# A change to a kernel

A Trainium2 kernel in raw Bass. Each change is traced through the code before it is run; then its result is given, and at the end why.

## The inputs

From the reference program:

~~~python
D_MODEL = 1024
BATCH = 1
SEQ = 1024
DEPTH = 1
GRID_W = 64
D_MIX = D_MODEL
D_CONV = D_MIX // 2
D_ATTN = D_MIX - D_CONV
HEAD_DIM = 64
N_HEADS = D_ATTN // HEAD_DIM
CONV_WIDTH = 31
NA_ROWS = 8
NA_COLS = 16
D_FF = -(-8 * D_MODEL // (3 * 256)) * 256
D_IN = 2 * D_CONV + 3 * D_ATTN
EPS = 1e-6
CHUNK = 64
POOL_WIDTH = D_MODEL // 2
POOL_WINDOWS = (2, 4, 8, 16)
N_POOL_GROUPS = len(POOL_WINDOWS)
POOL_GROUP = POOL_WIDTH // N_POOL_GROUPS
SB_WIDTH = D_MODEL - POOL_WIDTH
SB_HEAD_DIM = 64
SB_HEADS = SB_WIDTH // SB_HEAD_DIM
Q_BLOCK = 128
D_FF_2 = 4 * D_MODEL
PLE_DIM = 256
IN_WIDTH = POOL_WIDTH + 3 * SB_WIDTH
_drawn_inputs = setup_inputs
def setup_inputs(seed=0):
    out = dict(first_inputs(seed))
    for name, value in second_inputs(seed + 1).items():
        if name != "x":
            out[name + "_2"] = value
    return out
def setup_inputs(seed=0):
    import zlib
    import numpy as np
    out = dict(_drawn_inputs(seed))
    spreads = {}
    factors = {'norm1_g': 4.86,
     'q_norm_g': 8.0,
     'k_norm_g': 8.0,
     'rpb': 5.461,
     'dw_bias': 10.656,
     'conv_ln_g': 18.336,
     'conv_ln_b': 17.838,
     'norm2_g': 3.87,
     'pool_scale_2': 21.576,
     'g_ple_2': 19.654,
     'g_mix_pre_2': 8.0,
     'g_sb_2': 8.0,
     'g_mix_post_2': 8.0,
     'g_mlp_pre_2': 8.0,
     'g_mlp_post_2': 8.0}
    for name, (base, spread) in spreads.items():
        noise = np.random.default_rng([zlib.crc32(name.encode()), seed]).standard_normal(out[name].shape)
        drawn = base * np.exp(spread * noise) if base else spread * noise
        out[name] = __import__('jax').numpy.asarray(drawn.astype(out[name].dtype))
    for name, factor in factors.items():
        out[name] = (out[name] * factor).astype(out[name].dtype)
    return out
~~~

## The kernel

This version passes the check below. Parts that the changes do not touch are left out, as marked.

~~~python
import concourse.bass as bass
from concourse import mybir
from contextlib import ExitStack
T = 1024
D = 1024
P = 128
KD = D // P
H2 = T // 2
EPS = 1e-6
GRID_W, ROWS, NA_ROWS, NA_COLS = 64, 16, 8, 16
HEADS, DH = 8, 64
TAPS = 31
PADT = TAPS // 2
FF1, FF2 = 2816, 4096
G = 4
NG1, TAIL = FF1 // P // G, FF1 // P % G
NG2 = FF2 // P // G
MASKED = -1.0e30
WINDOWS = (2, 4, 8, 16)
U_GLU = 0
U_QKV = U_GLU + 8
U_OUT = U_QKV + 12
U_FF = U_OUT + 8
U_TAIL = U_FF + NG1 * 3 * G
U_POOL = U_TAIL + 2 * TAIL + 4
U_QKV2 = U_POOL + 4
U_OUT2 = U_QKV2 + 12
U_MLP = U_OUT2 + 8
U_PLEP = U_MLP + NG2 * 2 * G
U_PLEG = U_PLEP + 4
U_END = U_PLEG + 8
class Chain:
    def __init__(self, eng, sem):
        self.eng, self.sem, self.base, self.local, self.i, self.per = eng, sem, 0, 0, None, 0
    def __call__(self, ins):
        ins.then_inc(self.sem, 1)
        self.local += 1
        return self.local
    def wait(self, mark=None):
        mark = self.local if mark is None else mark
        value = self.base + mark
        self.eng.wait_ge(self.sem, value if self.i is None else self.i * self.per + value)
    def enter(self, i, per):
        self.base, self.local, self.i, self.per = self.base + self.local, 0, i, per
    def leave(self, turns):
        assert self.local == self.per, (self.local, self.per)
        self.base, self.local, self.i = self.base + turns * self.per, 0, None
def key_rows(rp):
    first = [min(max(r - NA_ROWS // 2, 0), ROWS - NA_ROWS) for r in (2 * rp, 2 * rp + 1)]
    return first[0], first[1] + NA_ROWS - first[0]
def sb_tiles():
    out = []
    for h in range(2):
        for half in range(2):
            for b in range(4 * half + 3, -1, -1):
                lo = max(0, b * P - half * H2)
                out.append((h, half, b, lo, H2 - lo))
    return out
GAINS = (("norm1", 8), ("norm2", 8), ("g_mix_pre", 8), ("g_mix_post", 8), ("g_mlp_pre", 8),
         ("g_mlp_post", 8), ("g_ple", 8), ("q_g", 1), ("k_g", 1), ("dw_bias", 4), ("ln_g", 4),
         ("ln_b", 4), ("pool_scale", 4), ("g_sb", 4))
def up32(n):
    return -(-n // 32) * 32
def gains_at():
    at, out = 0, {}
    for name, n in GAINS:
        out[name] = at
        at += n
    return out
def program(nc, x, w_glu, w_qkv, w_out, w_ff, w_ffd, w_tail, w_taild, gains, taps, rpb,
            p_t, w_in2, w_pool, w_out2, w_mlp, w_mlpd, w_plep, w_pleg, out):
    f32, f32r = mybir.dt.float32, mybir.dt.float32r
    ALU, ACT = mybir.AluOpType, mybir.ActivationFunctionType
    ctx = ExitStack()
    with ctx:
        base = 16512
        def at(name, shape, offset, dt=f32):
            return nc.alloc_sbuf_tensor_at(name, shape, dt, offset=base + offset)
        def sem(name):
            return ctx.enter_context(nc.semaphore(name))
        KB32 = 4 * KD * T
        X = at("residual", [P, KD, T], 0)
        INH = at("input_hi", [P, KD, T], KB32, f32r)
        INL = at("input_lo", [P, KD, T], 2 * KB32, f32r)
        QK0 = 3 * KB32
        R2 = 4 * KB32
        W0 = 5 * KB32
        RAW = at("weight_raw", [P, 2, 1024], W0)
        WH = at("weight_hi", [P, 2, 1024], W0 + 8192, f32r)
        WL = at("weight_lo", [P, 2, 1024], W0 + 16384, f32r)
        S0 = W0 + 24576
        RS = at("token_scale", [P, T], S0)
        SQ = at("squares", [P, T], S0 + 4096)
        TA = at("work_a", [P, T], S0 + 8192)
        TB = at("work_b", [P, T], S0 + 12288)
        TC = at("work_c", [P, T], S0 + 16384)
        C0 = S0 + 20480
        IDENT = at("identity", [P, P], C0)
        MEAN = at("mean_all", [P, P], C0 + 512)
        MEANH = at("mean_head", [P, P], C0 + 1024)
        NGAIN = gains.shape[1]
        GN = at("gains_sb", [P, NGAIN], C0 + 1536)
        TP = at("taps_sb", [P, 4, TAPS], C0 + 1536 + up32(4 * NGAIN))
        C1 = C0 + 1536 + up32(4 * NGAIN) + up32(16 * TAPS)
        EPSC = at("eps_col", [P, 2], C1)
        ZERO = at("zero_col", [P, 1], C1 + 64)
        GS = at("qk_gain", [P, 2], C1 + 32)
        UP = at("glu_padded", [P, 4, T + 2 * PADT], 0)
        UW = 4 * (T + 2 * PADT)
        U4 = up32(4 * UW)
        BT = [at(f"bias_table{i}", [P, 16, GRID_W], U4 + 4096 * i) for i in range(2)]
        BI = at("bias_inner", [P, 9, GRID_W], U4 + 8192)
        SB = [at(f"scores{i}", [P, 9 * GRID_W], U4 + 8192 + 2304 * (i + 1)) for i in range(2)]
        ST = at("softmax_stats", [P, 3, 16], U4 + 8192 + 3 * 2304)
        OC = [at(f"attn_out{c}", [P, T], up32(c * UW)) for c in range(4)]
        QH, QL, KH, KL = (at(n, [P, T], QK0 + 4096 * i, f32r)
                          for i, n in enumerate(("q_hi", "q_lo", "k_hi", "k_lo")))
        V = at("v_tokens", [P, 8, P], QK0 + 16384)
        PT = [at(f"probs_t{i}", [P, 5, P], QK0 + 20480 + 2560 * i) for i in range(2)]
        Y = at("conv_out", [P, 4, T], R2)
        NEG = at("masked_tile", [P, T], R2 + 16384)
        LT = [at(f"ln_work{c}", [P, T], R2 + 16384 + 4096 * c) for c in range(4)]
        HH = at("hidden_hi", [P, G, T], R2, f32r)
        HL = at("hidden_lo", [P, G, T], R2 + 16384, f32r)
        UB = at("pool_u", [P, 4, T], R2)
        OB = [at(f"sb_out{c}", [P, T], QK0 + 16384 + 4096 * c) for c in range(4)]
        V2 = at("v2_tokens", [P, 8, P], R2 + 16384)
        NTRI = at("minus_tri", [P, P], R2 + 20480)
        NONE = at("minus_ones", [P, P], R2 + 20992)
        NMASK = at("diag_masked", [P, P], R2 + 21504)
        KEEP = at("diag_keep", [P, P], R2 + 22016)
        WP = at("w_pool_sb", [P, 4, P], R2 + 22528)
        EX = [at(f"sb_e{i}", [P, H2], R2 + 24576 + 2048 * i) for i in range(2)]
        SP_ = [at(f"sb_softplus{i}", [P, H2], R2 + 28672 + 2048 * i) for i in range(2)]
        RUN = [at(f"sb_running{i}", [P, H2], o) for i, o in enumerate((S0 + 4096, R2 + 22528))]
        AW = [at("sb_weights0", [P, H2], S0 + 6144), TA[:, 0:H2]]
        MM = at("branch_out", [P, KD, T], QK0)
        PPH = at("ple_in_hi", [P, 2, T], 2 * KB32, f32r)
        PPL = at("ple_in_lo", [P, 2, T], 2 * KB32 + 8192, f32r)
        GL = at("gate_lo", [P, KD, T], QK0, f32r)
        EMB = at("embedding", [P, KD, T], KB32)
        GT = at("gate_out", [P, KD, T], R2)
        PPF = at("ple_in", [P, 2, T], 2 * KB32 + 16384)
        PS = ctx.enter_context(nc.psum_tensor("ps", [P, 8, H2], f32))
        def bank(b, n=2):
            return PS[:, b:b + n, :].rearrange("p b t -> p (b t)")
        names = """w_loaded0 w_loaded1 w_hi w_split unit_done bank_free consts_ready gains_in x_in0 x_in1 x_in2 x_in3
            split_hi split_lo sq_ready sq_added mean_done ln_exp scale_ready
            glu_sig qk_sq norm_sum qk_y0 qk_scaled qk_hi qk_lo v_tr v_ready
            neg_ready neg_out table_out bt_in0 bt_in1 bi_ready scores_done scores_max probs_done probs_scaled
            pt_done pt_sb pv_done head_done conv_out_done attn_out_done
            ln_in ln_mean ln_cent ln_sq ln_ssq ln_var ln_y0 ln_norm ln_silu mix_hi mix_lo
            aux_free ff_silu ff_h ff_hi ff_lo ff_acc
            act_chain dve_chain pool_chain
            sb_const sb_z sb_abs sb_lse sb_sp sb_cum sb_exp sb_pv sb_o sb_osq sb_osum
            sb_o0 sb_on pool_d pool_y pool_done q2_hi q2_lo v2_tr v2_ready pool_w_in
            post_sq post_y0 post_rs post_x
            ple_p_in ple_hi ple_lo ple_sig ple_out stored post_scaled x_first""".split()
        s = {n: sem(n) for n in names}
        block = ctx.enter_context(nc.Block())
        pool_, act_, dve_ = nc.gpsimd, nc.scalar, nc.vector
        g_of = gains_at()
        def g(name, k=0):
            return GN[:, g_of[name] + k:g_of[name] + k + 1]
        BD = nc.dram_tensor("bias_tables", [HEADS, P, 16 * GRID_W], f32).ap()
        N_TABLE_DMAS = 2 * (HEADS + NA_COLS - 1)
        @block.sync
        def _(sp):
            def load_unit(u, slot, src, width=1024):
                if not isinstance(u, int) or u >= 2:
                    sp.wait_ge(s["w_split"], u - 1)
                sp.dma_start(RAW[:, slot, 0:width], src).then_inc(s[f"w_loaded{slot}"], 16)
            def load_units(u0, w, n, width=1024):
                with sp.Fori(0, n // 2) as i:
                    for slot in range(2):
                        load_unit(i * 2 + u0 + slot, slot, w[bass.ds(i * 2 + slot, 1), :, :]
                                  .rearrange("u p n -> (u p) n"), width)
            sp.dma_start(GN[:], gains).then_inc(s["gains_in"], 16)
            sp.dma_start(TP[:], taps).then_inc(s["gains_in"], 16)
            load_unit(0, 0, w_glu[0])
            sp.dma_start(X[:, 0, :], x[:, 0, :]).then_inc(s["x_first"], 16)
            load_unit(1, 1, w_glu[1])
            sp.dma_start(X[:, 1, :], x[:, 1, :]).then_inc(s["x_in0"], 16)
# ... lines 184 to 215 left out
            for j in range(16):
                load_unit(U_POOL + j, j % 2, w_in2[j])
                if j == 1:
                    sp.wait_ge(s["unit_done"], U_POOL)
                    sp.dma_start(WP[:], w_pool).then_inc(s["pool_w_in"], 16)
            load_units(U_OUT2, w_out2, 8)
# ... lines 222 to 234 left out
            for k in range(KD):
                sp.wait_ge(s["ple_out"], k + 1)
                sp.dma_start(out[:, k, :], X[:, k, :]).then_inc(s["stored"], 16)
            sp.wait_ge(s["stored"], 16 * KD)
        @block.gpsimd
        def _(pool):
            pool_.memset(NEG[:], MASKED).then_inc(s["neg_ready"], 1)
            chain = Chain(pool, s["pool_chain"])
            chain(pool_.memset(EPSC[:, 0:1], EPS))
# ... lines 244 to 254 left out
            chain.wait()
            pool_.memset(EPSC[:, 1:2], EPS).then_inc(s["consts_ready"], 1)
            def split(u, slot, turn, width=1024):
                pool.wait_ge(s[f"w_loaded{slot}"], turn)
                if not isinstance(u, int) or u >= 2:
                    pool.wait_ge(s["unit_done"], u - 1)
                raw = RAW[:, slot, 0:width]
                pool_.tensor_tensor(WH[:, slot, 0:width], raw, ZERO[:].to_broadcast([P, width]), ALU.add).then_inc(s["w_hi"], 1)
                pool.wait_ge(s["w_hi"], u + 1)
                pool_.tensor_tensor(WL[:, slot, 0:width], raw, WH[:, slot, 0:width].bitcast(f32),
                                    ALU.subtract).then_inc(s["w_split"], 1)
            def splits(u0, n, width=1024):
                with pool.Fori(0, n // 2) as i:
                    for slot in range(2):
                        split(i * 2 + (u0 + slot), slot, i * 16 + 8 * u0 + 16, width)
# ... lines 270 to 272 left out
            splits(U_TAIL + 2 * TAIL, 4, TAIL * 256)
            pool.wait_ge(s["unit_done"], U_POOL)
            chain(pool_.memset(NTRI[:], -1.0))
            chain(pool_.memset(NMASK[:], 0.0))
            chain(pool_.memset(KEEP[:], 1.0))
            chain(pool_.memset(NONE[:], -1.0))
            chain.wait()
            chain(pool_.affine_select(out=NTRI[:], in_=NTRI[:], compare_op=ALU.is_ge, fill=0.0,
                                      base=0, pattern=[[-1, P]], channel_multiplier=1))
            chain(pool_.affine_select(out=NMASK[:], in_=NMASK[:], compare_op=ALU.is_ge, fill=MASKED,
                                      base=-1, pattern=[[1, P]], channel_multiplier=-1))
            chain(pool_.affine_select(out=KEEP[:], in_=KEEP[:], compare_op=ALU.is_ge, fill=0.0,
                                      base=-1, pattern=[[1, P]], channel_multiplier=-1))
            chain.wait()
            pool_.memset(EPSC[:, 1:2], EPS).then_inc(s["sb_const"], 1)
            splits(U_POOL, U_MLP + 2 - U_POOL)
            pool.wait_ge(s["scale_ready"], 4)
            for k in range(1, KD):
                pool_.tensor_tensor(MM[:, k, :], MM[:, k, :], RS[:], ALU.mult).then_inc(s["post_scaled"], 1)
            splits(U_MLP + 2, U_PLEP - U_MLP - 2)
            splits(U_PLEP, 4, 512)
            splits(U_PLEG, 2)
            def add_square(k):
                pool.wait_ge(s["sq_ready"], 6 * KD + k + 1)
                pool.wait_ge(s["sq_added"], 6 * KD + k)
                pool_.tensor_tensor(SQ[:], (TA, TB)[k % 2][:], SQ[:] if k else ZERO[:].to_broadcast([P, T]),
                                    ALU.add).then_inc(s["sq_added"], 1)
            pool.wait_ge(s["mean_done"], 6)
            for k in range(KD - 2):
                add_square(k)
# ... lines 303 to 308 left out
        def _(pe):
            mm = nc.tensor.matmul
            def unit(u, slot, b, kc=8, nc_=1, inh=INH, inl=INL, k_ready=None):
                pe.wait_ge(s["w_split"], u + 1)
                for k in range(kc):
                    if k_ready:
                        k_ready(k)
                    last = chunk(slot, b, k, kc, nc_, inh, inl)
                last.then_inc(s["unit_done"], 1)
            def chunk(slot, b, k, kc=8, nc_=1, inh=INH, inl=INL):
                n = P * nc_
                for step, (w, a) in enumerate(((WH, inh), (WH, inl), (WL, inh))):
                    for c in range(nc_):
                        for h in range(2):
                            last = mm(PS[:, b + 2 * c + h, :],
                                      w[:, slot, k * n + P * c:k * n + P * (c + 1)],
                                      a[:, k, h * H2:(h + 1) * H2],
                                      start=(k == 0 and step == 0),
                                      stop=(k == kc - 1 and step == 2))
                return last
            def first_two(u, k_ready, inh=INH, inl=INL):
                order = [(j, k) for k in range(6) for j in range(2)] + [(0, 6), (0, 7), (1, 6), (1, 7)]
                for j, k in order:
                    if k == 0:
                        pe.wait_ge(s["w_split"], u + j + 1)
                    if j == 0:
                        k_ready(k)
                    last = chunk(j, 2 * j, k, inh=inh, inl=inl)
                    if k == KD - 1:
                        last.then_inc(s["unit_done"], 1)
            def mean(mat, src, b, signal):
                for h in range(2):
                    last = mm(PS[:, b + h, :], mat[:], src[:, h * H2:(h + 1) * H2], start=True, stop=True)
                last.then_inc(s[signal], 1)
            def inputs(hi0, lo0):
                def ready(k):
                    pe.wait_ge(s["split_hi"], hi0 + k + 1)
                    pe.wait_ge(s["split_lo"], lo0 + k + 1)
                return ready
# ... lines 348 to 368 left out
                def head_sum(j):
                    def at_chunk(k):
                        if k == 3 - 2 * j:
                            pe.wait_ge(s["qk_sq"], 2 * c + j + 1)
                            if c == 3 and j:
                                pe.wait_ge(s["ln_cent"], 4)
                            if c and j:
                                pe.wait_ge(s["attn_out_done"], c)
                            elif c:
                                pe.wait_ge(s["pt_sb"], 16 * c)
                            mean(MEANH, (SQ, TC)[j], 4 + 2 * j, "norm_sum")
                    return at_chunk
# ... lines 381 to 401 left out
                def turn(n):
                    _, nk = key_rows(n % 8)
                    pe.wait_ge(s["probs_scaled"], 16 * c + n + 1)
                    if n:
                        pe.wait_ge(s["pt_sb"], 16 * c + n)
                    else:
                        pe.wait_ge(s["v_ready"], c + 1)
                    for b in range(5 if nk == 9 else 4):
                        w = P if b < 4 else GRID_W
                        last = nc.tensor.transpose(PS[0:w, 4 + b // 4, (b % 4) * P:(b % 4 + 1) * P],
                                                   SB[n % 2][:, b * P:b * P + w], IDENT[:])
                    last.then_inc(s["pt_done"], 1)
                def values(n):
                    h, rp = n // 8, n % 8
                    ks, nk = key_rows(rp)
                    pe.wait_ge(s["pt_sb"], 16 * c + n + 1)
                    nb = 5 if nk == 9 else 4
                    for b in range(nb):
                        w = P if b < 4 else GRID_W
                        last = mm(PS[DH * h:DH * (h + 1), 6 + rp // 4, (rp % 4) * P:(rp % 4 + 1) * P],
                                  V[0:w, ks // 2 + b, DH * h:DH * (h + 1)], PT[n % 2][0:w, b, :],
                                  start=(b == 0), stop=(b == nb - 1), skip_group_check=True)
                    last.then_inc(s["pv_done"], 1)
# ... lines 425 to 454 left out
                def mix_ready(k):
                    pe.wait_ge(s["mix_hi"], k + 1)
                    pe.wait_ge(s["mix_lo"], k + 1)
                unit(u, j % 2, 2 * (j % 4), k_ready=mix_ready if j == 0 else None)
            def scale_sum(squares):
                pe.wait_ge(s["sq_added"], squares)
                mean(MEAN, SQ, 6, "mean_done")
            def scale_left(n):
                pe.wait_ge(s["scale_ready"], n)
# ... lines 464 to 485 left out
                    def hidden(k):
                        pe.wait_ge(s["ff_hi"], i * n_h + (split0 + k + 1))
                        pe.wait_ge(s["ff_lo"], i * n_h + (split0 + k + 1))
# ... lines 489 to 495 left out
            first_two(U_POOL, inputs(2 * KD, 2 * KD))
            pe.wait_ge(s["bank_free"], U_POOL)
            scale_sum(3 * KD)
            for j in range(2, 4):
# ... lines 500 to 503 left out
            def pool_product(j):
                pe.wait_ge(s["pool_d"], j + 1)
                b = 4 + 2 * (j % 2)
                for h in range(2):
                    last = mm(PS[:, b + h, :], WP[:, j, :], UB[:, j, h * H2:(h + 1) * H2], start=True, stop=True)
                last.then_inc(s["pool_y"], 1)
            pe.wait_ge(s["sb_const"], 1)
            tile = 0
            for c in range(4):
# ... lines 513 to 516 left out
                for j in range(3):
                    pe.wait_ge(s["bank_free"], u + j - 1)
                    unit(u + j, (u + j) % 2, 2 * ((u + j) % 2))
                    if c == 0 and j < 2:
                        pe.wait_ge(s["bank_free"], U_QKV2)
                        for m in (2 * j, 2 * j + 1):
                            if j:
# ... lines 524 to 538 left out
                def z_tile(n):
                    h, half, b, lo, w = tiles[n]
                    r = DH * h
                    if n >= 4:
                        pe.wait_ge(s["sb_exp"], c * len(tiles) + n - 3)
                    for q, k_, step in ((QH, KH, 0), (QL, KH, 1), (QH, KL, 2)):
                        last = mm(PS[:, n % 4, lo:], k_[r:r + DH, b * P:(b + 1) * P],
                                  q[r:r + DH, half * H2 + lo:(half + 1) * H2],
                                  start=(step == 0), stop=(step == 2), skip_group_check=True)
                    last.then_inc(s["sb_z"], 1)
                def cum_tile(n):
                    h, half, b, lo, w = tiles[n]
                    diag = b * P >= half * H2
                    pe.wait_ge(s["sb_sp"], c * len(tiles) + n + 1)
                    if diag:
                        mm(PS[:, n % 4, lo:lo + P], IDENT[:], NMASK[:], start=False, stop=False,
                           skip_group_check=True)
                    if b < 4 * half + 3:
                        mm(PS[:, n % 4, lo:], NONE[:], RUN[n % 2][:, lo:], start=False, stop=False,
                           skip_group_check=True)
                    mm(PS[:, n % 4, lo:], NTRI[:], SP_[n % 2][:, lo:], start=False, stop=True,
                       skip_group_check=True).then_inc(s["sb_cum"], 1)
                def pv_tile(n):
                    h, half, b, lo, w = tiles[n]
                    pe.wait_ge(s["sb_exp"], c * len(tiles) + n + 1)
                    if n == 0:
                        pe.wait_ge(s["v2_ready"], c + 1)
                        if c:
                            pe.wait_ge(s["sb_on"], c)
                    mm(PS[DH * h:DH * (h + 1), 6 + half, lo:], V2[:, b, DH * h:DH * (h + 1)],
                       AW[n % 2][:, lo:], start=(b == 4 * half + 3), stop=(b == 0),
                       skip_group_check=True).then_inc(s["sb_pv"], 1)
                z_tile(0)
                z_tile(1)
# ... lines 573 to 583 left out
            def mix_ready(k):
                if k == 2:
                    pe.wait_ge(s["sb_osq"], 4)
                    mean(MEANH, TA, 4, "sb_osum")
                pe.wait_ge(s["mix_hi"], 8 + k + 1)
                pe.wait_ge(s["mix_lo"], 8 + k + 1)
            pe.wait_ge(s["sb_exp"], tile)
            first_two(U_OUT2, mix_ready)
            for j in range(2, 8):
# ... lines 593 to 597 left out
                unit(u, j % 2, 2 * (j % 4))
            pe.wait_ge(s["bank_free"], U_MLP)
            scale_sum(4 * KD)
            ff_group(0, U_MLP, G, 1, NG1 * G + TAIL, first=True, ready=inputs(3 * KD, 3 * KD), scale=5)
            with pe.Fori(1, NG2) as i:
                ff_group(i, U_MLP, G, 1, NG1 * G + TAIL)
            for m in range(4):
# ... lines 605 to 612 left out
                def p_ready(k):
                    pe.wait_ge(s["ple_hi"], k + 1)
                    pe.wait_ge(s["ple_lo"], k + 1)
                unit(u, m % 2, b, kc=2, nc_=2, inh=PPH, inl=PPL,
                     k_ready=p_ready if m == 0 else None)
# ... lines 618 to 627 left out
        def _(act):
            chain = Chain(act, s["act_chain"])
            copy = lambda out, in_, scale=1.0: act_.activation(out, in_, ACT.Copy, scale=scale)
            lnexp = "natural_log_exp_and_others"
            sq_count = [0]
            def square(src, dst):
                n = sq_count[0]
                if n >= 2:
                    act.wait_ge(s["sq_added"], n - 1)
                act_.activation(dst, src, ACT.Square).then_inc(s["sq_ready"], 1)
                sq_count[0] += 1
            def first_guess(ps, dst, wait, value, signal, scale=1.0):
                act.wait_ge(s[wait], value)
                act_.preload_act_table_set(lnexp)
                chain(act_.activation(dst, ps, ACT.Ln, bias=EPSC[:, 0:1], scale=scale))
                chain.wait()
                act_.activation(dst, dst, ACT.Exp, scale=-0.5).then_inc(s[signal], 1)
            def hi(k, src, gain):
                act_.activation(INH[:, k, :], src, ACT.Identity, scale=gain).then_inc(s["split_hi"], 1)
            act.wait_ge(s["gains_in"], 32)
            act.wait_ge(s["consts_ready"], 1)
            for k in range(KD):
                act.wait_ge(s[f"x_in{k // 2}" if k else "x_first"], 16)
                hi(k, X[:, k, :], g("norm1", k))
                square(X[:, k, :], (TA, TB)[k % 2][:])
# ... lines 653 to 676 left out
            for c in range(4):
                act.wait_ge(s["bank_free"], 2 * c + 1)
                act_.activation(TB[:], TA[:], ACT.Sigmoid).then_inc(s["glu_sig"], 1)
                if c == 1:
                    bias_windows()
            MIX = [Y[:, c, :] for c in range(4)] + [OC[c][:] for c in range(4)]
            def mix_hi(k, src):
                copy(INH[:, k, :], src).then_inc(s["mix_hi"], 1)
            for c in range(4):
                def head_square(j):
                    act.wait_ge(s["bank_free"], U_QKV + 3 * c + j + 1)
                    if j and c:
                        act.wait_ge(s["v_tr"], c)
                    act_.activation((SQ, TC)[j][:], (TA, TB)[j][:], ACT.Square).then_inc(s["qk_sq"], 1)
                def head_hi(j):
                    act.wait_ge(s["qk_scaled"], 2 * c + j + 1)
                    if j == 0 and c:
                        act.wait_ge(s["scores_done"], 16 * c)
                    copy((QH, KH)[j][:], (TA, TB)[j][:]).then_inc(s["qk_hi"], 1)
# ... lines 696 to 712 left out
                    def exps(m):
                        wm = key_rows(m % 8)[1] * GRID_W
                        act.wait_ge(s["scores_max"], 16 * c + m + 1)
                        act_.activation(SB[m % 2][:, 0:wm], SB[m % 2][:, 0:wm], ACT.Exp, scale=-1.0,
                                        bias=ST[:, 0, m:m + 1], accum_out=ST[:, 1, m:m + 1])\
                            .then_inc(s["probs_done"], 1)
# ... lines 719 to 757 left out
            def ff_hi(i, u0, n_h, up, h0):
                for n in range(n_h):
                    act.wait_ge(s["bank_free"], i * (up * G + G) + (u0 + up * n + 1))
                    if up == 2:
                        act_.activation(TB[:], TA[:], ACT.Silu).then_inc(s["ff_silu"], 1)
                    else:
                        act_.activation(TB[:], TA[:], ACT.Square).then_inc(s["ff_silu"], 1)
                    if up == 2:
                        act.wait_ge(s["ff_h"], i * n_h + (h0 + n + 1))
# ... lines 767 to 775 left out
            def two_chunks(u0, name):
                for m in range(4):
                    act.wait_ge(s["bank_free"], u0 + m + 1)
                    for k in (2 * m, 2 * m + 1):
                        hi(k, X[:, k, :], g(name, k))
                    for k in (2 * m, 2 * m + 1):
                        square(X[:, k, :], (TA, TB)[k % 2][:])
# ... lines 783 to 787 left out
            for c in range(4):
                for j in range(2):
                    act.wait_ge(s["bank_free"], U_QKV2 + 3 * c + j + 1)
                    if c:
                        act.wait_ge(s["sb_z"], c * len(tiles))
                    copy((QH, KH)[j][:], (TA, TB)[j][:]).then_inc(s["q2_hi"], 1)
                act.wait_ge(s["v2_tr"], c + 1)
                if c:
                    act.wait_ge(s["sb_pv"], c * len(tiles))
                copy(V2[:, :, :].rearrange("p b d -> p (b d)"), bank(4)).then_inc(s["v2_ready"], 1)
                def lse(n):
                    h, half, b, lo, w = tiles[n]
                    act.wait_ge(s["sb_z"], c * len(tiles) + n + 1)
                    if n >= 2:
                        act.wait_ge(s["sb_sp"], c * len(tiles) + n - 1)
                    e = EX[n % 2][:, lo:]
                    chain(act_.activation(e, PS[:, n % 4, lo:], ACT.Abs))
                    chain.wait()
                    chain(act_.activation(e, e, ACT.Exp, scale=-1.0))
                    chain.wait()
                    act_.activation(e, e, ACT.Ln, bias=1.0).then_inc(s["sb_lse"], 1)
                lse(0)
                for n in range(len(tiles)):
                    h, half, b, lo, w = tiles[n]
                    if n + 1 < len(tiles):
                        lse(n + 1)
                    act.wait_ge(s["sb_cum"], c * len(tiles) + n + 1)
                    if n >= 2:
                        act.wait_ge(s["sb_pv"], c * len(tiles) + n - 1)
                    act_.activation(AW[n % 2][:, lo:], PS[:, n % 4, lo:], ACT.Exp).then_inc(s["sb_exp"], 1)
                    if c == 3 and n % 3 == 0 and n < 21:
                        if n == 0:
                            act.wait_ge(s["unit_done"], U_OUT2)
                            act.wait_ge(s["pool_done"], 4)
                            act.wait_ge(s["sb_on"], 3)
                        mix_hi(n // 3, MIX2[n // 3])
                act.wait_ge(s["sb_pv"], (c + 1) * len(tiles))
                chain(copy(OB[c][:], bank(6)))
                chain.wait()
                act_.activation(TA[:], OB[c][:], ACT.Square).then_inc(s["sb_osq"], 1)
                first_guess(bank(4), TB[:], "sb_osum", c + 1, "sb_o0")
            act.wait_ge(s["sb_on"], 4)
            mix_hi(7, OB[3][:])
            for k in range(KD):
                act.wait_ge(s["bank_free"], U_OUT2 + k + 1)
                square(MM[:, k, :], (TA, TB)[k % 2][:])
            first_guess(bank(6), RS[:], "mean_done", 4, "ln_exp")
# ... lines 835 to 839 left out
            with act.Fori(0, NG2) as i:
                ff_hi(i, U_MLP, G, 1, NG1 * G + TAIL)
            act.wait_ge(s["ple_p_in"], 16)
            for k in range(2):
                copy(PPH[:, k, :], PPF[:, k, :]).then_inc(s["ple_hi"], 1)
            for m in range(4):
                act.wait_ge(s["bank_free"], U_PLEP - 4 + m + 1)
                for k in (2 * m, 2 * m + 1):
                    square(MM[:, k, :], (TA, TB)[k % 2][:])
            def embedding(m):
                act.wait_ge(s["unit_done"], U_PLEP + m + 1)
                chain(copy(EMB[:, 2 * m, :], bank((0, 0, 4, 0)[m])))
                copy(EMB[:, 2 * m + 1, :], bank((2, 2, 6, 2)[m])).then_inc(s["bank_free"], 1)
# ... lines 853 to 864 left out
            def gate(k):
                act.wait_ge(s["unit_done"], U_PLEG + k + 1)
                act_.activation(GT[:, k, :], bank(2 * (k % 3)), ACT.Sigmoid).then_inc(s["bank_free"], 1)
# ... lines 868 to 873 left out
        def _(dve):
# ... lines 875 to 877 left out
            def add_square():
                n = added[0]
                dve.wait_ge(s["sq_ready"], n + 1)
                if n % KD:
                    dve.wait_ge(s["sq_added"], n)
                t = (TA, TB)[n % 2]
                if n % KD == 0:
                    dve_.tensor_copy(SQ[:], t[:]).then_inc(s["sq_added"], 1)
                else:
                    tt(SQ[:], SQ[:], t[:], ALU.add).then_inc(s["sq_added"], 1)
                added[0] += 1
            def refine(ps, y0, scale=1.0):
                chain(stt(ps, ps, EPS / scale, y0, ALU.add, ALU.mult))
                chain.wait()
                chain(stt(ps, ps, -0.5 * scale, y0, ALU.mult, ALU.mult))
                chain.wait()
                return stt(y0, ps, 1.5, y0, ALU.add, ALU.mult)
            def lo(k, src, gain=1.0):
                stt(INL[:, k, :], src, gain, INH[:, k, :].bitcast(f32), ALU.mult, ALU.subtract)\
                    .then_inc(s["split_lo"], 1)
            def scale_from(n):
                dve.wait_ge(s["ln_exp"], n)
                refine(bank(6), RS[:]).then_inc(s["scale_ready"], 1)
                dve.wait_ge(s["scale_ready"], n)
# ... lines 902 to 942 left out
            MIX = [Y[:, c, :] for c in range(4)] + [OC[c][:] for c in range(4)]
            def mix_lo(k, src, n0):
                dve.wait_ge(s["mix_hi"], n0 + k + 1)
                tt(INL[:, k, :], src, INH[:, k, :].bitcast(f32), ALU.subtract).then_inc(s["mix_lo"], 1)
# ... lines 947 to 950 left out
                def evac(j, t):
                    dve.wait_ge(s["unit_done"], u + j + 1)
                    tt(t[:], bank(2 * ((u + j) % 2)), RS[:], ALU.mult).then_inc(s["bank_free"], 1)
                    dve.wait_ge(s["bank_free"], u + j + 1)
                def head_refine(j):
                    dve.wait_ge(s["qk_y0"], 2 * c + j + 1)
                    chain(refine(bank(4 + 2 * j), (SQ, TC)[j][:]))
                def head_scale(j):
                    t = (TA, TB)[j]
                    chain.wait()
                    stt(t[:], t[:], GS[:, j:j + 1], (SQ, TC)[j][:], ALU.mult, ALU.mult).then_inc(s["qk_scaled"], 1)
                def head_lo(j):
                    dve.wait_ge(s["qk_hi"], 2 * c + j + 1)
                    tt((QL, KL)[j][:], (TA, TB)[j][:], (QH, KH)[j][:].bitcast(f32), ALU.subtract)\
                        .then_inc(s["qk_lo"], 1)
                def probs(m):
                    w = key_rows(m % 8)[1] * GRID_W
                    dve.wait_ge(s["probs_done"], 16 * c + m + 1)
                    chain(dve_.reciprocal(ST[:, 2, m:m + 1], ST[:, 1, m:m + 1]))
                    chain.wait()
                    ts(SB[m % 2][:, 0:w], SB[m % 2][:, 0:w], ST[:, 2, m:m + 1], None, ALU.mult)\
                        .then_inc(s["probs_scaled"], 1)
# ... lines 973 to 1088 left out
            def tail_lo(m):
                if m:
                    add_square()
                for k in (2 * m, 2 * m + 1):
                    dve.wait_ge(s["split_hi"], 2 * KD + k + 1)
                    lo(k, X[:, k, :], g("g_mix_pre", k))
                add_square()
# ... lines 1096 to 1105 left out
            def pool_in(j):
                dve.wait_ge(s["unit_done"], U_POOL + j + 1)
                tt(UB[:, j, :], bank(2 * (j % 4)), RS[:], ALU.mult).then_inc(s["bank_free"], 1)
                dve.wait_ge(s["bank_free"], U_POOL + j + 1)
            def pooled(j):
                w = WINDOWS[j]
# ... lines 1112 to 1120 left out
                chain.wait()
                stt(UB[:, j, :], src, 1.0 / w, UB[:, j, :], ALU.mult, ALU.subtract).then_inc(s["pool_d"], 1)
                dve.wait_ge(s["pool_d"], j + 1)
            def pool_out(j):
                dve.wait_ge(s["pool_y"], j + 1)
                ts(UB[:, j, :], bank(4 + 2 * (j % 2)), g("pool_scale", j), None, ALU.mult).then_inc(s["pool_done"], 1)
# ... lines 1127 to 1136 left out
            for c in range(4):
                u = U_QKV2 + 3 * c
                def evac2(j, t):
                    dve.wait_ge(s["unit_done"], u + j + 1)
                    stt(t[:], bank(2 * ((u + j) % 2)), DH ** -0.5 if j == 0 else 1.0, RS[:],
                        ALU.mult, ALU.mult).then_inc(s["bank_free"], 1)
                    dve.wait_ge(s["bank_free"], u + j + 1)
# ... lines 1144 to 1147 left out
                        .then_inc(s["q2_lo"], 1)
                    if c == 0:
                        pool_out(2 * j)
                        pool_out(2 * j + 1)
                evac2(2, TC)
                dve.wait_ge(s["q2_lo"], 2 * c + 2)
                for n in range(len(tiles)):
                    h, half, b, l0, w = tiles[n]
                    N = c * len(tiles) + n
                    sp_ = SP_[n % 2]
                    dve.wait_ge(s["sb_lse"], N + 1)
                    if n >= 2:
                        dve.wait_ge(s["sb_cum"], N - 1)
                    if b < 4 * half + 3:
                        top, pl = tiles[n - 1][2] == 4 * half + 3, tiles[n - 1][3]
                        before = SP_[(n - 1) % 2][:, pl:]
                        run, run0 = RUN[n % 2], RUN[(n - 1) % 2]
                        if pl > l0:
                            chain(dve_.memset(run[:, l0:pl], 0.0))
                        if top:
                            chain(dve_.tensor_copy(run[:, pl:], before))
                        else:
                            chain(tt(run[:, pl:], run0[:, pl:], before, ALU.add))
                        chain.wait()
                    softplus = stt(sp_[:, l0:], PS[:, n % 4, l0:], 0.0, EX[n % 2][:, l0:], ALU.max, ALU.add)
                    if b * P >= half * H2:
                        chain(softplus)
                        chain.wait()
                        softplus = tt(sp_[:, l0:l0 + P], sp_[:, l0:l0 + P], KEEP[:], ALU.mult)
                    softplus.then_inc(s["sb_sp"], 1)
                    dve.wait_ge(s["sb_sp"], N + 1)
                    if c == 3 and n % 3 == 2 and n < 21:
                        mix_lo(n // 3, MIX2[n // 3], 8)
                dve.wait_ge(s["sb_o0"], c + 1)
                chain(refine(bank(4), TB[:]))
                chain.wait()
                stt(OB[c][:], OB[c][:], g("g_sb", c), TB[:], ALU.mult, ALU.mult).then_inc(s["sb_on"], 1)
                dve.wait_ge(s["sb_on"], c + 1)
            mix_lo(7, OB[3][:], 8)
            dve.wait_ge(s["mix_lo"], 16)
            for k in range(KD):
                dve.wait_ge(s["unit_done"], U_OUT2 + k + 1)
                dve_.tensor_copy(MM[:, k, :], bank(2 * (k % 4))).then_inc(s["bank_free"], 1)
                if k:
                    add_square()
            add_square()
            scale_from(4)
            for k in range(KD):
                if k == 0:
                    chain(tt(MM[:, 0, :], MM[:, 0, :], RS[:], ALU.mult))
                    chain.wait()
                else:
                    dve.wait_ge(s["post_scaled"], k)
                stt(X[:, k, :], MM[:, k, :], g("g_mix_post", k), X[:, k, :], ALU.mult, ALU.add)\
                    .then_inc(s["post_x"], 1)
# ... lines 1203 to 1214 left out
            with dve.Fori(1, NG2 - 1) as i:
                dve.wait_ge(s["bank_free"], i * (2 * G) + U_MLP)
                dve.wait_ge(s["ff_acc"], i * 4 + 4 * (NG1 + 1))
                ff_lo(i, U_MLP, G, 1, h0, MM)
            def p_and_squares(m):
                if m == 0:
                    for k in range(2):
                        dve.wait_ge(s["ple_hi"], k + 1)
                        tt(PPL[:, k, :], PPF[:, k, :], PPH[:, k, :].bitcast(f32), ALU.subtract)\
                            .then_inc(s["ple_lo"], 1)
                add_square()
                if m:
                    add_square()
            dve.wait_ge(s["bank_free"], (NG2 - 1) * (2 * G) + U_MLP)
            dve.wait_ge(s["ff_acc"], (NG2 - 1) * 4 + 4 * (NG1 + 1))
            ff_lo(NG2 - 1, U_MLP, G, 1, h0, MM, beside=p_and_squares)
            add_square()
            scale_from(6)
            for k in range(KD):
                chain(stt(MM[:, k, :], MM[:, k, :], g("g_mlp_post", k), RS[:], ALU.mult, ALU.mult))
                chain.wait()
                tt(X[:, k, :], X[:, k, :], MM[:, k, :], ALU.add).then_inc(s["post_x"], 1)
                dve.wait_ge(s["post_x"], KD + k + 1)
                if k:
# ... lines 1239 to 1253 left out
def units(w, k_chunks, cols):
    k, n = w.shape
    w = w.reshape(k // (P * k_chunks), k_chunks, P, n // cols, cols)
    return w.transpose(0, 3, 2, 1, 4).reshape(-1, P, k_chunks * cols)
def columns(*vectors):
    import numpy as np
    return np.concatenate([v.reshape(-1, P).T for v in vectors], axis=1)
def kernel(x, norm1_g, w_in, q_norm_g, k_norm_g, rpb, dw_kernel, dw_bias, conv_ln_g, conv_ln_b, w_out,
# ... lines 1262 to 1267 left out
    def interleave(*ws):
        return np.stack(ws, axis=1).reshape(-1, *ws[0].shape[1:])
    def chunks(a):
        return a.T.reshape(-1, P, T).transpose(1, 0, 2)
# ... lines 1272 to 1301 left out
    for name, a in arrays.items():
        arrays[name] = a = np.ascontiguousarray(a)
        aps[name] = nc.dram_tensor(name, a.shape, mybir.dt.from_np(a.dtype), kind="ExternalInput").ap()
    aps["out"] = nc.dram_tensor("out", (P, KD, T), mybir.dt.float32, kind="ExternalOutput").ap()
# ... lines 1306 to 1310 left out
~~~

## The check

Each version is built for the chip and then run in the instruction-level simulator with its race detector on. The run must end, and the outputs must be finite and agree with the reference within bounds. A version can fail by a data race, a semaphore race, a deadlock, NaN or inf, wrong values, a read of memory that it has not written, or a refusal by the build. The simulator fills memory that was never written with NaN and refuses most reads of bytes that still belong to an earlier tile.

## Change 1, to the kernel above

~~~diff
--- before.py
+++ after.py
@@ -56,6 +56,8 @@
                 lo = max(0, b * P - half * H2)
                 out.append((h, half, b, lo, H2 - lo))
     return out
+def runs_to(tiles, n):
+    return sum(b != 4 * half + 3 for _, half, b, _, _ in tiles[:n + 1])
 GAINS = (("norm1", 8), ("norm2", 8), ("g_mix_pre", 8), ("g_mix_post", 8), ("g_mlp_pre", 8),
          ("g_mlp_post", 8), ("g_ple", 8), ("q_g", 1), ("k_g", 1), ("dw_bias", 4), ("ln_g", 4),
          ("ln_b", 4), ("pool_scale", 4), ("g_sb", 4))
@@ -131,7 +133,9 @@
         KEEP = at("diag_keep", [P, P], R2 + 22016)
         WP = at("w_pool_sb", [P, 4, P], R2 + 22528)
         EX = [at(f"sb_e{i}", [P, H2], R2 + 24576 + 2048 * i) for i in range(2)]
-        SP_ = [at(f"sb_softplus{i}", [P, H2], R2 + 28672 + 2048 * i) for i in range(2)]
+        SPH = [at(f"sb_softplus_hi{i}", [P, H2], R2 + 28672 + 2048 * i, f32r) for i in range(2)]
+        SPL = [at(f"sb_softplus_lo{i}", [P, H2], S0 + 12288 + 2048 * i, f32r) for i in range(2)]
+        NTRIR = at("minus_tri_r", [P, P], C1 + 96, f32r)
         RUN = [at(f"sb_running{i}", [P, H2], o) for i, o in enumerate((S0 + 4096, R2 + 22528))]
         AW = [at("sb_weights0", [P, H2], S0 + 6144), TA[:, 0:H2]]
         MM = at("branch_out", [P, KD, T], QK0)
@@ -155,11 +159,12 @@
             sb_const sb_z sb_abs sb_lse sb_sp sb_cum sb_exp sb_pv sb_o sb_osq sb_osum
             sb_o0 sb_on pool_d pool_y pool_done q2_hi q2_lo v2_tr v2_ready pool_w_in
             post_sq post_y0 post_rs post_x
-            ple_p_in ple_hi ple_lo ple_sig ple_out stored post_scaled x_first""".split()
+            ple_p_in ple_hi ple_lo ple_sig ple_out stored post_scaled x_first sb_soft sb_run""".split()
         s = {n: sem(n) for n in names}
         block = ctx.enter_context(nc.Block())
         pool_, act_, dve_ = nc.gpsimd, nc.scalar, nc.vector
         g_of = gains_at()
+        RUNS = runs_to(sb_tiles(), len(sb_tiles()))
         def g(name, k=0):
             return GN[:, g_of[name] + k:g_of[name] + k + 1]
         BD = nc.dram_tensor("bias_tables", [HEADS, P, 16 * GRID_W], f32).ap()
@@ -284,8 +289,31 @@
             chain(pool_.affine_select(out=KEEP[:], in_=KEEP[:], compare_op=ALU.is_ge, fill=0.0,
                                       base=-1, pattern=[[1, P]], channel_multiplier=-1))
             chain.wait()
-            pool_.memset(EPSC[:, 1:2], EPS).then_inc(s["sb_const"], 1)
-            splits(U_POOL, U_MLP + 2 - U_POOL)
+            pool_.tensor_tensor(NTRIR[:], NTRI[:], ZERO[:].to_broadcast([P, P]), ALU.add).then_inc(s["sb_const"], 1)
+            splits(U_POOL, U_QKV2 - U_POOL)
+            tiles = sb_tiles()
+            for c in range(4):
+                u = U_QKV2 + 3 * c
+                for v in range(u if c == 0 else u + 2, min(u + 5, U_OUT2 + 2)):
+                    split(v, v % 2, 8 * (v - v % 2) + 16)
+                for n, (h, half, b, l0, w) in enumerate(tiles):
+                    if b == 4 * half + 3:
+                        continue
+                    N = c * len(tiles) + n
+                    pool.wait_ge(s["sb_soft"], N)
+                    if n >= 2:
+                        pool.wait_ge(s["sb_cum"], N - 1)
+                    top, pl = tiles[n - 1][2] == 4 * half + 3, tiles[n - 1][3]
+                    before = EX[(n - 1) % 2][:, pl:]
+                    run, run0 = RUN[n % 2], RUN[(n - 1) % 2]
+                    if pl > l0:
+                        chain(pool_.memset(run[:, l0:pl], 0.0))
+                    if not top:
+                        pool.wait_ge(s["sb_run"], c * RUNS + runs_to(tiles, n - 1))
+                    chain.wait()
+                    pool_.tensor_tensor(run[:, pl:], ZERO[:].to_broadcast([P, H2 - pl]) if top else run0[:, pl:],
+                                        before, ALU.add).then_inc(s["sb_run"], 1)
+            splits(U_OUT2 + 2, U_MLP - U_OUT2)
             pool.wait_ge(s["scale_ready"], 4)
             for k in range(1, KD):
                 pool_.tensor_tensor(MM[:, k, :], MM[:, k, :], RS[:], ALU.mult).then_inc(s["post_scaled"], 1)
@@ -549,14 +577,17 @@
                 def cum_tile(n):
                     h, half, b, lo, w = tiles[n]
                     diag = b * P >= half * H2
-                    pe.wait_ge(s["sb_sp"], c * len(tiles) + n + 1)
                     if diag:
                         mm(PS[:, n % 4, lo:lo + P], IDENT[:], NMASK[:], start=False, stop=False,
                            skip_group_check=True)
                     if b < 4 * half + 3:
+                        pe.wait_ge(s["sb_run"], c * RUNS + runs_to(tiles, n))
                         mm(PS[:, n % 4, lo:], NONE[:], RUN[n % 2][:, lo:], start=False, stop=False,
                            skip_group_check=True)
-                    mm(PS[:, n % 4, lo:], NTRI[:], SP_[n % 2][:, lo:], start=False, stop=True,
+                    pe.wait_ge(s["sb_sp"], c * len(tiles) + n + 1)
+                    mm(PS[:, n % 4, lo:], NTRIR[:], SPH[n % 2][:, lo:], start=False, stop=False,
+                       skip_group_check=True)
+                    mm(PS[:, n % 4, lo:], NTRIR[:], SPL[n % 2][:, lo:], start=False, stop=True,
                        skip_group_check=True).then_inc(s["sb_cum"], 1)
                 def pv_tile(n):
                     h, half, b, lo, w = tiles[n]
@@ -637,8 +668,8 @@
                 act_.activation(dst, src, ACT.Square).then_inc(s["sq_ready"], 1)
                 sq_count[0] += 1
             def first_guess(ps, dst, wait, value, signal, scale=1.0):
+                act_.preload_act_table_set(lnexp)
                 act.wait_ge(s[wait], value)
-                act_.preload_act_table_set(lnexp)
                 chain(act_.activation(dst, ps, ACT.Ln, bias=EPSC[:, 0:1], scale=scale))
                 chain.wait()
                 act_.activation(dst, dst, ACT.Exp, scale=-0.5).then_inc(s[signal], 1)
@@ -800,6 +831,7 @@
                     act.wait_ge(s["sb_z"], c * len(tiles) + n + 1)
                     if n >= 2:
                         act.wait_ge(s["sb_sp"], c * len(tiles) + n - 1)
+                        act.wait_ge(s["sb_run"], c * RUNS + runs_to(tiles, n - 1))
                     e = EX[n % 2][:, lo:]
                     chain(act_.activation(e, PS[:, n % 4, lo:], ACT.Abs))
                     chain.wait()
@@ -1154,28 +1186,21 @@
                 for n in range(len(tiles)):
                     h, half, b, l0, w = tiles[n]
                     N = c * len(tiles) + n
-                    sp_ = SP_[n % 2]
+                    e = EX[n % 2]
                     dve.wait_ge(s["sb_lse"], N + 1)
-                    if n >= 2:
-                        dve.wait_ge(s["sb_cum"], N - 1)
-                    if b < 4 * half + 3:
-                        top, pl = tiles[n - 1][2] == 4 * half + 3, tiles[n - 1][3]
-                        before = SP_[(n - 1) % 2][:, pl:]
-                        run, run0 = RUN[n % 2], RUN[(n - 1) % 2]
-                        if pl > l0:
-                            chain(dve_.memset(run[:, l0:pl], 0.0))
-                        if top:
-                            chain(dve_.tensor_copy(run[:, pl:], before))
-                        else:
-                            chain(tt(run[:, pl:], run0[:, pl:], before, ALU.add))
-                        chain.wait()
-                    softplus = stt(sp_[:, l0:], PS[:, n % 4, l0:], 0.0, EX[n % 2][:, l0:], ALU.max, ALU.add)
+                    softplus = stt(e[:, l0:], PS[:, n % 4, l0:], 0.0, e[:, l0:], ALU.max, ALU.add)
                     if b * P >= half * H2:
                         chain(softplus)
                         chain.wait()
-                        softplus = tt(sp_[:, l0:l0 + P], sp_[:, l0:l0 + P], KEEP[:], ALU.mult)
-                    softplus.then_inc(s["sb_sp"], 1)
-                    dve.wait_ge(s["sb_sp"], N + 1)
+                        softplus = tt(e[:, l0:l0 + P], e[:, l0:l0 + P], KEEP[:], ALU.mult)
+                    softplus.then_inc(s["sb_soft"], 1)
+                    dve.wait_ge(s["sb_soft"], N + 1)
+                    if n >= 2:
+                        dve.wait_ge(s["sb_cum"], N - 1)
+                    chain(dve_.tensor_copy(SPH[n % 2][:, l0:], e[:, l0:]))
+                    chain.wait()
+                    tt(SPL[n % 2][:, l0:], e[:, l0:], SPH[n % 2][:, l0:].bitcast(f32), ALU.subtract)\
+                        .then_inc(s["sb_sp"], 1)
                     if c == 3 and n % 3 == 2 and n < 21:
                         mix_lo(n // 3, MIX2[n // 3], 8)
                 dve.wait_ge(s["sb_o0"], c + 1)
@@ -1188,9 +1213,7 @@
             for k in range(KD):
                 dve.wait_ge(s["unit_done"], U_OUT2 + k + 1)
                 dve_.tensor_copy(MM[:, k, :], bank(2 * (k % 4))).then_inc(s["bank_free"], 1)
-                if k:
-                    add_square()
-            add_square()
+                add_square()
             scale_from(4)
             for k in range(KD):
                 if k == 0:
~~~

### Trace

1. The diff, in order.
   - `runs_to` counts the non-top tiles up to n.
   - `SP_` becomes `SPH` (same bytes) and `SPL` at S0+12288; `NTRIR` goes at C1+96.
   - Semaphores `sb_soft` and `sb_run` and the constant `RUNS` are new.
   - Pool: `sb_const` now sits on the write of `NTRIR`; `splits` is cut up, and Pool builds `RUN`.
   - PE: `cum_tile` gets a `sb_run` wait, its `sb_sp` wait moves down, and two f32r matmuls replace one.
   - ACT: `first_guess` preloads its table before its wait; `lse` waits for `sb_run`.
   - DVE: softplus is made in place in `EX`, then split into `SPH` and `SPL`; the out2 `add_square` calls move.

2. Space. Offsets: S0 = 188416, C0 = 208896, and C1 = 208896 + 1536 + 320 + 512 = 211264, taking 78 gain columns from `GAINS`. `NTRIR` ends at 211264 + 96 + 512 = 211872; with base 16512 that is 228384. The Trainium skill's SBUF page gives 224 KiB active, 229376, so 992 bytes remain. `ZERO` ends at C1+68, so `NTRIR` overlaps nothing there. `kernel`'s gain array is left out, so its width rests on `GAINS`.

3. `SPL` covers S0+12288 to S0+16384, all of `TB`. Is `TB` live during the tiles? `evac2(1)` fills it, ACT copies it into `KH`, and DVE passes `dve.wait_ge(s["q2_lo"], 2 * c + 2)` before the tiles. `first_guess` writes `TB` after `sb_osum`, and by then ACT has waited for `sb_cum` of tile 23, which follows the last PE read of `SPL`. The next c's `evac2` follows DVE's own `sb_on` wait. This reuse is ordered.

4. Pool's unit schedule, with U_POOL = 96, U_QKV2 = 100, U_OUT2 = 112, U_MLP = 120. `splits(96, 4)` makes 96 to 99. The loop makes 100–104, 105–107, 108–110 and 111–113. Then `splits(114, 8)` makes 114–121, and the old call also stopped at 121. For v = 105 the turn is 8*104+16 = 848, as the `Fori` form gives. Does a split wait on work beyond Pool's next step? Split 104 wants `unit_done` 103, that is unit 102, which is c = 0's own third unit; split 113 wants unit 111, split just before. No cycle arises here.

5. `RUN` on Pool. Tiles run b = 3,2,1,0 then 7 to 0 per head, 24 per c; `RUNS` = 20.
   - n = 1: waits `sb_soft` 1, zeros `RUN[1][:, 256:384]`, then writes from 384 using `EX[0]`; `sb_run` = 1. `RUN[1]` shares bytes with `WP`; DVE passed `pool_y` 4 in its `pool_out` calls before the first `sb_soft`, so PE's reads of `WP` are over.
   - n = 2: `sb_cum` 1, memset, then `sb_run` 1 before reading `RUN[1]`. The memset precedes that wait, but n = 1's operation took its other source from `ZERO`.
   - n = 3: the memset covers `RUN[1][:, 0:128]`, while tile 2 reads `RUN[1]` from 384 upward (its `pl` is tile 1's 256, so from 256). Those are disjoint.
   - n = 23: no memset, `sb_cum` 22 and `sb_run` 19 of this c, both correct counts.

   Pool has no PSUM operand in any of this.

6. `EX` reuse. `lse(n+1)` overwrites the buffer that Pool reads for run n; it waits `runs_to(tiles, n)`, which includes run n, and `sb_sp` through tile n-1. The DVE in-place chain waits between its softplus and mask steps, then passes `sb_soft`. `SPH[n % 2]` is rewritten only after `sb_cum` for tile n-2. These close.

7. Now `cum_tile`. The old code opened with `pe.wait_ge(s["sb_sp"], c * len(tiles) + n + 1)`, which also told PE that ACT's `Abs` and DVE's softplus had finished reading `PS[:, n % 4, lo:]`. The new code issues the `IDENT`/`NMASK` matmul into `PS[:, n % 4, lo:lo + P]` before any wait of its own. Does something else protect those z values?
   For c = 0, n = 0: h = 0, half = 0, b = 3, lo = 384, so `diag` holds. `z_tile(0)` fills bank 0, columns 384–511, and raises `sb_z`. ACT then reads them in `Abs`; after three activations `sb_lse` lets DVE read them again in `stt(e[:, l0:], PS[:, n % 4, l0:], 0.0, ...)`. `sb_soft` 1, and later `sb_sp` 1, report that read. The printed PE code waits on neither before the mask matmul.

8. For a middle tile, n = 5: half 1, b = 6, lo = 256, `diag` again. The mask matmul has no own wait. The next matmul, with `NONE` and `RUN[1]`, waits `sb_run` 4. Run 5 itself was gated by `pool.wait_ge(s["sb_soft"], N)` with N = 5, meaning tiles 0 to 4; tile 5's softplus would make it 6. So this write to bank 1 is also unordered against DVE's read of tile 5. For n = 23, not diagonal, the same off-by-one-tile holds: `sb_run` 20 rests on `sb_soft` 23, while tile 23's read is the 24th.

9. Lines 573 to 583, which call `cum_tile`, are left out. Could an earlier printed wait inside that order help? `pv_tile(n-1)` waits `sb_exp` for tile n-1, and ACT issues `lse(n)` ahead of that exponential; at best this covers `Abs`, not DVE's read. `z_tile` waits on still older exponentials. `sb_soft` is a new name, and the diff shows its only waits, on Pool and DVE. A hidden PE wait on `sb_sp` for tile n would be needed; nothing printed implies one, and the removed line did that job.

10. The effect: the skill's PSUM page says TensorE writing while ScalarE or VectorE reads the same bank and quadrant raises a collision, and that the hardware does not arbitrate. Here the very same columns are involved, and the values could also gain `MASKED` before softplus reads them.

11. The rest, briefly. `NTRIR` with `SPH` and `SPL` is f32r on both sides, written by DVE or Pool outputs of that dtype; `sb_const` follows the write. The preload move leaves no activation between it and `Ln`. The out2 loop still calls `add_square` eight times, and ACT's squares need only `bank_free` and older `sq_added`, so it proceeds.

12. Weighing: waits, counts, space and the shared bytes hold. The moved `sb_sp` wait leaves the mask and running-sum matmuls unordered with DVE's read of z, and with ACT's read at tile 0. The first diagonal tile meets it on any schedule the detector examines, ahead of any wrong value. The forecast is a data race in PSUM; the reservation is the unseen caller lines.

Verdict before the run: it fails with a data race (chance of passing: 6 in 100).

### Result

The version failed with a data race.

~~~text
PsumBankConflict: PSUM bank conflict (core 0): Activation READ(ps) and the earlier PE WRITE(ps) both use PSUM bank 0, partitions 0-31, and nothing orders them: the earlier instruction is PE instruction #5796 and engine Activation is only synchronized with PE instructions through #5789.
Prior Instruction I-5983 :  PE Matmult out=[dt.float32@ps_set+384:[[4096, 128], [1, 128]]] in=[dt.float32@diag_masked_102_set:[[128, 128], [1, 128]], dt.float32@identity_60_set:[[128, 128], [1, 128]]] start_tensor_calc=False stop_tensor_calc=False tile_size=(128, 128) tile_position=(0, 0) 
Current Instruction I-10099 : ACT Activation wait:S[sb_z]>=1 out=[dt.float32@sb_e0_105_set+384:[[512, 128], [1, 128]]] in=[dt.float32@ps_set+384:[[4096, 128], [1, 128]], 0, 1, 0] func=ActivationFunctionType.Abs  update:S[act_chain]++1
~~~

## Trying a fix

Step 7 found this: PE #5796 is the mask matmul on bank 0 from column 384, and ACT's `Abs`, waiting only `sb_z` 1, is ordered with PE through #5789. The moved `sb_sp` wait caused it. A `sb_soft` wait for tile n before `cum_tile`'s first matmul covers ACT's and DVE's reads, including step 8's running-sum case.

~~~diff
--- before.py
+++ after.py
@@ -578,4 +578,5 @@
                     h, half, b, lo, w = tiles[n]
                     diag = b * P >= half * H2
+                    pe.wait_ge(s["sb_soft"], c * len(tiles) + n + 1)
                     if diag:
                         mm(PS[:, n % 4, lo:lo + P], IDENT[:], NMASK[:], start=False, stop=False,
~~~

DVE raises `sb_soft` for tile n only after `sb_lse`, hence after ACT's `Abs`, and after its own PSUM read, so every write in `cum_tile` follows both. The count is the tile's number plus one. That increment needs `sb_lse` but not this tile's `sb_cum`, so no cycle appears, and `SPH` and `SPL` keep their `sb_sp` wait. The remaining risk is a fault hidden later in Pool's new running sums or the split's reuse of `TB`; their printed orderings hold. Chance of passing: 83 in 100.

The patched version passed the check.

The run confirms that the `sb_soft` wait removes the reported conflict; the patched version was not run on a chip. It cures the fault: every matmul of `cum_tile` now follows both reads of z. Given up is the overlap of the mask and running-sum matmuls with softplus; both may still precede the `SPH`/`SPL` split. No other printed place needs mending.

## Why change 1 failed

The deciding rule is the skill's PSUM page: two engines on one bank and quadrant must be ordered. Before the change, the `sb_sp` wait that opened `cum_tile` gave that order.

A chip could be harmed (not run): `PSUM_COLLISION` and wrong reads. A mask landing first would alter only entries that `KEEP` zeroes anyway; a running-sum matmul landing first would change entries that are kept.

The trace in hindsight. Step 7 decided it, with step 8 extending it to the later tiles; the read that the message shows is the one steps 7 and 12 included. One false phrase, in step 5: tile 2 "reads `RUN[1]` from 384 upward"; the start is 256, as its own parenthesis then gives, and the memset of 0 to 128 stays disjoint. Step 9 rested on left-out caller lines; the message settles that no hidden wait ordered tile 0, and it shows nothing of step 8's later tiles, which rest on the printed code and those left-out lines. Step 2's gain width also rested on unseen lines; the build accepted the space. The running-sum exposure of step 8 is absent from the patched version.

To carry over. When a wait is moved below some matmuls that write a PSUM bank, list every access by another engine to that bank and its quadrants that the old wait also covered. Check that each matmul now ahead of the wait is still ordered with those accesses, and comes after every read that needs the earlier values.
